# A change to a kernel

A Trainium2 kernel in raw Bass. Each change is traced through the code before it is run; then its result is given, and at the end why.

## The inputs

From the reference program:

~~~python
D_MODEL = 1024
BATCH = 1
SEQ = 256
DEPTH = 2
EPS = 1e-6
NEG_INF = -1e30
HEAD_DIM = 64
ATT_HEADS = 8
ATT_WIDTH = ATT_HEADS * HEAD_DIM
MOBA_BLOCK = 256
MOBA_TOPK = 3
MOBA_Q_CHUNK = 32
ROPE_THETA = 10000.0
CONV_WIDTH = 256
CONV_GROUPS = 4
CONV_KERNEL = 31
GLA_HEADS = 4
GLA_DK = 64
GLA_DV = 64
GLA_KWIDTH = GLA_HEADS * GLA_DK
GLA_VWIDTH = GLA_HEADS * GLA_DV
GLA_GATE_RANK = 16
GLA_TAU = 16.0
GLA_CHUNK = 64
MIX_WIDTH = ATT_WIDTH + CONV_WIDTH + GLA_VWIDTH
IN_WIDTH = 3 * ATT_WIDTH + 2 * CONV_WIDTH + 2 * GLA_KWIDTH + 2 * GLA_VWIDTH + GLA_GATE_RANK
D_FF = 2816
FFN_RES = 0.5
N_MOD = 9
DEPTH_2 = 4
N_MIXERS = 3
MEM_LEN = 256
DA_HEADS = 8
DA_QK_DIM = 64
DA_V_DIM = 2 * DA_QK_DIM
Q_BLOCK = 128
REL_BUCKETS = 32
REL_MAX_DIST = 128
HG_EXPAND = 128
HG_HEADS = D_MODEL // HG_EXPAND
HG_V_DIM = D_MODEL // HG_HEADS
HG_CHUNK = 64
SG_CHUNK = 128
SG_GROUPS = 8
SG_WIDTH = D_MODEL
SG_GROUP_DIM = SG_WIDTH // SG_GROUPS
CA_HEADS = 4
CA_HEAD_DIM = D_MODEL // CA_HEADS
def setup_inputs(seed=0):
    out = dict(first_inputs(seed))
    for name, value in second_inputs(seed + 1).items():
        if name != "x":
            out[name + "_2"] = value
    return out
def setup_inputs(seed=0):
    import zlib
    import numpy as np
    out = dict(_drawn_inputs(seed))
    spreads = {}
    factors = {'ffn1_norm': 2.807,
     'q_norm': 8.0,
     'k_norm': 8.0,
     'conv_b': 2.83,
     'conv_norm_g': 2.887,
     'conv_norm_b': 5.801,
     'gla_gate_b': 5.476,
     'gla_out_norm': 5.093,
     'ffn2_norm': 3.195,
     'norm_cross_2': 8.0,
     'norm_mem_2': 8.0,
     'norm_final_2': 2.819,
     'da_lk1_2': 3.573,
     'da_lk2_2': 6.297,
     'da_subln_2': 3.188,
     'hg_lower_bounds_2': 5.121,
     'hg_onorm_2': 6.033,
     'sg_vnorm_2': 8.0}
    for name, (base, spread) in spreads.items():
        noise = np.random.default_rng([zlib.crc32(name.encode()), seed]).standard_normal(out[name].shape)
        drawn = base * np.exp(spread * noise) if base else spread * noise
        out[name] = __import__('jax').numpy.asarray(drawn.astype(out[name].dtype))
    for name, factor in factors.items():
        out[name] = (out[name] * factor).astype(out[name].dtype)
    return out
~~~

## The kernel

This version passes the check below. Parts that the changes do not touch are left out, as marked.

~~~python
from contextlib import ExitStack
from itertools import chain, cycle
import numpy as np
import concourse.bass as bass
from concourse import mybir
F32 = mybir.dt.float32
F32R = mybir.dt.float32r
I32 = mybir.dt.int32
ALU = mybir.AluOpType
ACT = mybir.ActivationFunctionType
AX = mybir.AxisListType
P = 128
D = 1024
KT = D // P
# ... lines 15 to 23 left out
SLOTS = 4
UNIT = 2048
# ... lines 26 to 28 left out
ADA_BUFS = 4
# ... lines 30 to 118 left out
class Unit:
    def __init__(self, pos, slot, use, read, what, cols=256, token_major=False, bank=True, b=None):
        self.pos, self.slot, self.use, self.read, self.bank = pos, slot, use, read, bank
        self.what, self.cols, self.token_major = what, cols, token_major
        self.b = slot if b is None else b
class Plan:
# ... lines 125 to 139 left out
    def columns(self, w, c0, n, what, token_major=False, cols=256, bank=True):
        view = w.rearrange("(k p) m -> p k m", p=P)
        return [self.unit(view[:, :, c0 + 256 * i:c0 + 256 * i + cols], KT * cols, (what, i), cols, token_major, bank)
                for i in range(n)]
    def column(self, w, c0, what, i, b, token_major=False, cols=256, bank=True):
        view = w.rearrange("(k p) m -> p k m", p=P)
        return self.unit(view[:, :, c0 + 256 * i:c0 + 256 * i + cols], KT * cols, (what, i), cols, token_major, bank, b)
# ... lines 147 to 169 left out
def build(nc, a, out):
    ctx = ExitStack()
    with ctx:
        def sb(name, shape, dt=F32):
            return ctx.enter_context(nc.sbuf_tensor(name, shape, dt))
        def sem(name):
            return ctx.enter_context(nc.semaphore(name))
        raw = sb("raw", [P, SLOTS, UNIT])
# ... lines 178 to 205 left out
        W = sb("work", [P, 12860])
        ps = ctx.enter_context(nc.psum_tensor("ps", [P, 8, 512], F32))
        line = nc.dram_tensor("bias_line", (8, 384), F32, kind="Internal").ap()
        scratch = nc.dram_tensor("bias_rows", (P, 8, 384), F32, kind="Internal").ap()
        def const(name, rows=P):
            at, n = CONST[name]
            return con[0:rows, at:at + n]
        ident, ones, block = const("ident"), const("ones"), const("block")
        eps = const("eps")
        def col(name, i=0, n=1):
            tile, at = ROWS[name]
            return vec[:, VEC[tile] + at + i:VEC[tile] + at + i + n]
        def work(at, *dims):
            n = int(np.prod(dims))
            v = W[:, at:at + n]
            if len(dims) == 2:
                return v.rearrange("p (a b) -> p a b", a=dims[0])
            if len(dims) == 3:
                return v.rearrange("p (a b c) -> p a b c", a=dims[0], b=dims[1])
            return v
        norm_x = work(0, KT, S)
        silu_a, product = work(2048, 2, S), work(2560, 2, S)
        tok = work(2048, ST, D)
        tok_x = raw[:, 1, :].rearrange("p (t d) -> p t d", t=ST)
        tok_mem, mem = work(8192, ST, D), work(10240, KT, S)
        ada_acc, ada_raw = work(3584, 4, 256), work(4608, ADA_BUFS, KT, 256)
        rows = raw[:, 3, 0:512].rearrange("p (t c) -> p t c", t=4)
        conv_rows = raw[:, 3, 512:1024].rearrange("p (l c) -> p l c", l=DEPTH1)
        bucket = raw[:, 3, 1024:1408]
        bias_line = raw[:, 3, 1408:1792]
        bias_rows, bias_cols = raw[:, 3, 1792:1824], raw[:, 3, 1824:1832]
        lam_in, lb = work(3072, 4, P), work(3072, 16, KT)
        angle, turns = work(3072, S), work(3328, S)
        pos_i, turned_sin, turned_cos = cs[:, 0, :].bitcast(I32), cs[:, 1, :], cs[:, 0, :]
        mq, mk, mv = work(0, 4, S), work(1024, 4, S), work(2048, ST, 512)
        m_s, m_pt = work(3072, 2, 384), work(3840, 2, 384)
        conv_h, conv_acc = work(11776, 2, S + CONV_K - 1), work(12348, 2, S)
        m_sq, m_rs = work(4608, 512), work(5120, 512)
        m_t, m_rope = work(5632, 2, 512), work(6656, 512)
        c_q, c_k, c_f = work(7168, 2, S), work(7680, 2, S), work(8192, 2, S)
        c_v, c_r = work(8704, ST, S), work(9216, 2, S)
        c_A = work(9728, 4, 3 * P)
        gate_min, gate_abs, conv_sq = work(9728, 2, S), work(10240, 2, S), work(11776, 512)
        conv_y = work(11264, 2, S)
        c_g, conv_sig = work(8192, S), conv_y
        gate_sum, decay_in, growth_in, k_end = c_f, gate_abs, gate_min, c_f
        reset, intra = rstd[:, 1, :], rstd[:, 0, 0:P]
        decay = stat[:, :, 12:16]
        dq, dk, dv = work(0, KT, S), work(2048, KT, S), work(4096, ST, D)
        d_bias, d_s, d_pt = work(6144, 8, S), work(8192, 2, 2, 384), work(9728, 2, 384)
        d_sq, d_rs = work(10496, 512), work(11008, 512)
        hq, hk, hf, hv = work(0, KT, S), work(2048, KT, S), work(4096, KT, S), work(6144, ST, D)
        h_A = work(8192, 8, 3 * P)
        h_sq = work(4096, 4, 512)
        h_rs = [work(at, 512) for at in (11264, 11264, 3072, 3584)]
        h_gate = [work(at, 2, S) for at in (0, 512, 2048, 1024)]
        h_xv = [work(at, ST, 256) for at in (2560, 6144, 7168, 6656)]
        su, sv = work(0, KT, S), work(2048, ST, D)
        s_wT, s_bias, s_w, s_t = work(4096, 8, P), work(5120, 8, P), work(6144, 8, P), work(7168, 2, 512)
        s_junk = work(8192, D)
        s_xv = [work(at, ST, 256) for at in (6144, 6656, 10240, 10752)]
        xk_early = work(11776, 4, S)
        xk, xq, xv = work(2048, KT, S), work(4096, KT, S), work(6144, ST, D)
        x_p, x_pt = work(8192, 2, 512), work(9216, 2, 512)
        landed = [sem(f"unit_landed{i}") for i in range(SLOTS)]
        hi_done = [sem(f"unit_hi{i}") for i in range(SLOTS)]
        lo_done = [sem(f"unit_lo{i}") for i in range(SLOTS)]
        used = [sem(f"unit_used{i}") for i in range(SLOTS)]
        read = [sem(f"bank_read{i}") for i in range(SLOTS)]
        q = {n: sem(n) for n in (
            "const_in const_rest mem_in token_in rows_first rows_in misc_in line_out bias_out aux_in "
            "rows_turned misc_turned bias_mm vec_copied tok_turned tok_copied pro_v pro_s c_ready "
            "mem_turned mem_copied mem_sq mem_add mem_ss mem_ln mem_rs mem_t mem_hi mem_lo "
            "ada_sum ada_red ada_col "
            "ffn_out ffn_silu ffn_sr norm_sq norm_add norm_ss norm_ln norm_rs norm_gain norm_t norm_hi norm_lo "
            "ffn_hi ffn_lo ffn_scale x_new x_half sq_half "
            "gn_sq gn_ss gn_ln gn_rs gn_out rope_mm rope_cos rope_done "
            "gate_mm gate_s gate_v taps_v conv_mm conv_v conv_s conv_hi conv_lo "
            "scores_mm masked maxed exped scaled probs turned_mm turned values_mm values_hi values_lo "
            "level_mm level_up level_cp tree_mm tree_out tree_hi tree_lo "
            "gla_v gla_s gla_zero gla_mm gla_cp gla_tokens gla_out gla_hi gla_lo "
            "lower_done mix_f sgu_v sgu_s sgu_mm sgu_hi sgu_lo final_x final_mm final_c out_done").split()}
        ada_landed = [sem(f"ada_landed{i}") for i in range(ADA_BUFS)]
        class Lane:
            def __init__(self, name, steps):
                self.sem, self.steps = q[name], steps.split()
            @property
            def step(self):
                return self.sem, 1
            def at(self, i, name):
                return self.sem, i * len(self.steps) + self.steps.index(name) + 1
        PRO = Lane("pro_v", "vec vec_rest cols line cols_s lam_m lam_s pos ang sin_a sin_b sin_c sin_d sin_e sin_f sin cos_a cos_b "
                   "cos_c cos_d cos_e cos_f cos_g cos lam_d lam mx_a mx_b mx_c mx_d sum_a sum_b sum_c "
                   "inv e0 e1 lb_a lb lb_rest")
        GLA = Lane("gla_v", "ones reset below within intra sums k_in decay q_in k_end q_far k_far")
        FIRST_ROWS = ("c", "ffn1_norm", "ada_b0")
        LEVELS = 9
        LAM_INIT = [0.8 - 0.6 * float(np.exp(-0.3 * 3 * j)) for j in range(2)]
        DIFF_ORDER = (("dq", 0, 0), ("dk", 1, 0), ("dv", 2, 0), ("dq", 0, 1), ("dk", 1, 1), ("dv", 2, 1), ("dq", 0, 2),
                      ("dk", 1, 2), ("dv", 2, 2), ("dq", 0, 3), ("dk", 1, 3), ("dv", 2, 3))
        MIX_ORDER = (("conv_g", 1792, 0, 256), ("conv_a", 1536, 0, 256), ("c_g", 2960, 0, P), ("mq", 0, 0, 256),
                     ("mk", 512, 0, 256), ("mq", 0, 1, 256), ("mk", 512, 1, 256), ("mv", 1024, 0, 256),
                     ("c_k", 2304, 0, 256), ("c_q", 2048, 0, 256), ("mv", 1024, 1, 256), ("c_v", 2560, 0, 256),
                     ("c_r", 2816, 0, 256))
        LEAD = 5
        HGRN_ORDER = (("hf", 1, 0), ("hf", 1, 1), ("hq", 0, 0), ("hq", 0, 1), ("hq", 0, 2),
                      ("hq", 0, 3), ("hf", 1, 2), ("hf", 1, 3), ("hv", 2, 0), ("hv", 2, 1), ("hv", 2, 2),
                      ("hv", 2, 3), ("hgate", 3, 0), ("hgate", 3, 1), ("hgate", 3, 2), ("hxv", 4, 0),
                      ("hgate", 3, 3), ("hxv", 4, 1), ("hxv", 4, 2), ("hxv", 4, 3))
        H_FILL = (1, 1, 2, 1, 1, 2, 1, 1, 2, 1, 1, 1, 1, 1, 1, 1, 1, 2)
        H_DONE = [LEAD - 1 + sum(H_FILL[:g]) // 2 for g in range(len(H_FILL) + 1)]
        plan = Plan()
        stages = plan.stages
        tally = dict.fromkeys("add defer norm modnorm ffn gn heads masked pairs tree rope project out diff".split(), 0)
        def take(name, n=1):
            tally[name] += n
            return tally[name] - n
        last_use = [None]
        def norm(name, i, ready, bank, mod=None, source=None):
            st = Stage(kind="norm", i=take("norm"), gain=(name, KT * i), ready=ready, bank=bank, mod=mod,
                       source=source, free=last_use[0], pos=len(plan.stream), reads=list(plan.reads),
                       modnorm=take("modnorm", mod is not None))
            stages.append(st)
            return st
        def project(name, units, src="h", l=0):
            if src == "h":
                last_use[0] = units[-1]
            stages.append(Stage(kind="project", units=units, src=src, name=name, l=l, free=()))
            return units
        def out_project(w, mod=None, banks=None):
            units = [plan.column(w, 0, "out", n, banks[n] if banks else plan.slot) for n in range(4)]
            last_use[0] = units[-1]
            stages.append(Stage(kind="out", mixer=stages[-1], units=units, mod=mod, i=take("out")))
            return [(read[u.b], u.read + 1) for u in units]
        def ffn(w_in, w_out, mod=None, ada=None):
            st = plan.ffn(w_in, w_out)
            st.i, st.mod, st.ada = take("ffn"), mod, ada
            b = st.slots[1]
            last_use[0] = Unit(0, b, st.uses[b] + STEPS - 1, 0, None)
            stages.append(st)
            return [(q["x_new"], 4 * st.i + p + 1) for p in range(4)]
        stages.append(Stage(kind="prologue"))
        stages.append(Stage(kind="start"))
        ready = [(q["tok_copied"], p + 1) for p in range(4)]
        for l in range(DEPTH1):
            norm("ffn1_norm", l, ready, 2, mod=(l, 0))
            ready = ffn(a["ffn1_w_in"][l], a["ffn1_w_out"][l], mod=(l, 0), ada=((8, (4, 4) + 8 * (2,)), (52, 10 * (2,)))[l])
            norm("mix_norm", l, ready, 2, mod=(l, 1))
            w = a["mix_w_in"][l]
            units = [plan.column(w, c0, name, i, n % 3, token_major=name in ("mv", "c_v"), cols=cols, bank=name not in ("mq", "mk"))
                     for n, (name, c0, i, cols) in enumerate(MIX_ORDER)]
            last_use[0] = units[-1]
            stages.append(Stage(kind="mix1", l=l, units=units, last=units[-1], gn=take("gn", 5), heads=take("heads", 8),
                                masked=take("masked", 8), pairs=take("pairs", 4), rope=take("rope", 4),
                                reads=list(plan.reads)))
            mixed = stages[-1]
            ready = out_project(a["mix_w_out"][l], mod=(l, 1), banks=(1, 2, 0, 3))
            mixed.out = stages[-1]
            norm("ffn2_norm", l, ready, 4, mod=(l, 2))
            ready = ffn(a["ffn2_w_in"][l], a["ffn2_w_out"][l], mod=(l, 2), ada=(32, 10 * (2,)) if l == 0 else None)
        for i in range(DEPTH2):
            wkv = a["ca_w_kv_2"][i]
            pos = len(plan.stream)
            keys = plan.columns(wkv, 0, 2, "xk")
            st = norm("norm_mix_2", i, ready, 4)
            st.early, st.add, st.pos = True, take("add"), pos
# ... lines 372 to 393 left out
                                      token_major=at in (2, 4)) for name, at, n in HGRN_ORDER]
                st.reads = list(plan.reads)
                st.units = st.own
                st.by = {u.what: u for u in st.own}
                last_use[0] = st.by["hgate", 3]
                vunits = [st.by["hxv", n] for n in range(4)]
                stages.append(st)
                w_out = a["hg_w_out_2"][j]
            else:
                w = a["sg_w_in_2"][j]
                st = Stage(kind="sgu")
                st.own = plan.columns(w, 0, 1, "su") + plan.columns(w, D, 4, "sv", token_major=True)
                st.own += [plan.column(w, 0, "su", n, plan.slot) for n in (1, 2, 3)]
                st.gates, st.inner = st.own[:1] + st.own[5:], st.own[1:5]
                last_use[0] = st.own[-1]
                st.mem = vunits = plan.columns(wkv, D, 4, "sxv", token_major=True)
                st.units = st.own + st.mem
                stages.append(st)
                w_out = a["sg_w_out_2"][j]
            ready = out_project(w_out)
            pos = len(plan.stream)
            kunits = plan.columns(wkv, 512, 2, "xk2")
            st = norm("norm_cross_2", i, ready, 4)
            st.early, st.add, st.pos = True, take("add"), pos
            kunits = keys + project("cross", kunits, src="mem")
            stages[-1].late = st
            qunits = project("cross", plan.columns(a["ca_w_q_2"][i], 0, 4, "xq"))
            stages.append(Stage(kind="cross", units=kunits + vunits + qunits, last=qunits[-1], heads=take("heads", 4),
                                pairs=take("pairs", 4)))
            stages[-2].mixer = stages[-1]
            stages[-1].keys, stages[-1].queries, stages[-1].vals = kunits, qunits, vunits
            stages[-1].values = ([xv[:, :, 256 * h:256 * h + 256] for h in range(4)], h_xv, s_xv)[i % 3]
            ready = out_project(a["ca_w_o_2"][i])
            out_stage = stages[-1]
            out_stage.then = norm("norm_ffn_2", i, ready, 4)
            out_stage.then.defer, out_stage.then.add = take("defer"), take("add")
            ready = ffn(a["ffn_w_gu_2"][i], a["ffn_w_down_2"][i])
            stages[-1].defer, stages[-1].late = out_stage.then.defer, out_stage.then
        norm("norm_final_2", 0, ready, 2, source="final")
        stages.append(Stage(kind="final"))
        current = None
        for st in stages:
            if st.kind == "norm" and st.source is None:
                current = st.i
            st.h = current
        scaled_norms = [st for st in stages if st.kind == "norm" and st.defer is None]
        for turn, st in enumerate(scaled_norms):
            st.turn = turn
        n_norms = len(scaled_norms)
        n_stream = len(plan.stream)
        def all_read(units):
            need = {}
            for u in units:
                if u.bank:
                    need[u.b] = max(need.get(u.b, 0), u.read + 1)
            return [(read[s], n) for s, n in need.items()]
        def bank_read(u):
            return read[u.b], u.read + 1
        def product_of(u):
            return used[u.slot], u.use + 1
        def split_ahead(split):
            at = [0]
            last = {}
            def ahead(pos, far=AHEAD):
                while at[0] < n_stream and at[0] <= pos + far:
                    s, use, _, size = plan.stream[at[0]]
                    if last.get(s, -1) >= max(pos, 0):
                        return
                    split(s, use, size)
                    last[s] = at[0]
                    at[0] += 1
            return ahead
        def tiles4(v, cols, keep=slice(None)):
            return v.rearrange("p (c t) -> p c t", t=cols)[:, keep, :]
        def gate_parts(j):
            return (ghi[:, :, :], glo[:, :, :]) if j < STEPS - 1 else (fhi[:, 0:2, :], flo[:, 0:2, :])
        def ffn_pos(st, j):
            base = st.pos + 2 + 4 * (j - 1)
            return (st.pos, st.pos + 1, None, None) if j == 0 else (base, base + 1, base + 2, base + 3)
        def Lane_conv_s(l, k):
# ... lines 474 to 479 stand in the diff
        SG_V = SG_T = 4
        MIX_F = (0, 20)
        def mixer_tile(st, k):
            m = st.mixer
            if m.kind == "mix1":
                if k >= 6:
                    return q["gla_lo"], m.l + 1
                return (q["values_lo"], m.pairs + k + 1) if k < 4 else (q["conv_lo"], m.l + 1)
            if m.kind == "hgrn":
                return q["tree_lo"], tree_base(m.tree) + k // 2 + 1
            if m.kind == "sgu":
                return q["sgu_lo"], k // 2 + 1
            return q["values_lo"], m.pairs + k // 2 + 1
        def out_bank(st, n):
            b = st.units[n].b
            if st.mixer.kind == "mix1":
                return 6 if n == 3 else b
            taken = {"diff": (2, 3), "cross": (3,)}.get(st.mixer.kind, ())
            return 5 if n == 0 and b in taken else b
        def rows2(v):
            return v.rearrange("p (a b) -> p a b", a=2)
        def level_parts(v, m):
            return v.rearrange("p k (b h m) -> p (k b) h m", h=2, m=m)
        UPS = 1 + 3 * 7 - 1
        HALF = 4
        def half_tree(st, g):
            side, L = divmod(g, LEVELS)
            return st.tree + side, L, HALF * side
        def half_bank(tree, h, L):
            return 4 + 2 * ((LEVELS * tree + L) % 2) + h // 2
        block_ = ctx.enter_context(nc.Block())
        def flat(name):
            v = a[name]
            if len(v.shape) == 2:
                v = v.rearrange("a b -> (a b)")
            return v.rearrange("(r c) -> r c", c=P)
        def load_row(load, semaphore, name):
            tile, at = ROWS[name]
            if name in ("q_norm", "k_norm", "gla_out_norm"):
                for half in (0, HD):
                    load(semaphore, rows[at:at + DEPTH1, tile, half:half + HD], a[name])
            elif name.startswith("ada_b"):
                load(semaphore, rows[at:at + 72, tile, :],
                     a["ada_b"][int(name[-1])].rearrange("(r c) -> r c", c=P))
            else:
                src = flat(name)
                load(semaphore, rows[at:at + src.shape[0], tile, :], src)
        @block_.sync
        def _(sp):
            sent = [0]
            def load(semaphore, dst, src):
                sp.dma_start(dst, src).then_inc(semaphore, 16)
            def stream(upto):
                while sent[0] < min(upto, n_stream):
# ... lines 534 to 539 stand in the diff
                        sp.wait_ge(hi_done[s], use)
                    if use > 0:
                        sp.wait_ge(lo_done[s], use)
                    dst = raw[:, s, 0:size]
                    if size == D:
                        load(landed[s], dst, src)
                    else:
                        load(landed[s], dst.rearrange("p (k m) -> p k m", k=KT), src)
# ... lines 548 to 563 stand in the diff
                        ada(u)
                    stream(3)
                    for u in range(10, 12):
                        ada(u)
                    stream(5)
                    sp.wait_ge(*PRO.at(0, "line"))
                    load(q["line_out"], line, bias_line[0:8, :])
                elif st.kind == "ffn":
                    stream(st.pos + 2)
                    if st.ada:
                        u, per = st.ada
                        stream(st.pos + 2 + 4)
                        if st.i:
                            sp.wait_ge(q["norm_lo"], 8 * (st.h + 1))
                        for j in range(STEPS - 1):
                            stream(st.pos + 2 + 4 * (j + 1))
                            for n in range(per[j] if st.i or j else 0):
                                ada(u + n)
                            u += per[j]
                            if (st.i, j) == (0, 6):
                                c = a["constants"]
                                load(q["const_rest"], con[:, N_FIRST:], c[:, N_FIRST:N_RESIDENT])
                                sp.wait_ge(q["pro_s"], 1)
                                load(q["const_rest"], gate_w[112:128, :, :], a["gla_gate_w"].rearrange("l r c -> r l c"))
                    stream(st.pos + 2 + 4 * (STEPS - 1) + 2)
                elif st.kind in ("project", "mix1", "hgrn", "out", "diff", "sgu"):
                    if st.kind == "diff":
                        sp.wait_ge(q["ffn_lo"], STEPS * (3 + st.layer) + 1)
                        sp.wait_ge(q["bias_out"], 16)
                        src = bass.AP(tensor=scratch.tensor, offset=scratch.offset + P - 1,
                                      ap=[[8 * 384 - 1, P], [384, 8], [1, S]])
                        load(q["aux_in"], d_bias, src)
                    if st.kind == "sgu":
                        sp.wait_ge(q["ffn_lo"], STEPS * 5 + 1)
                        load(q["aux_in"], s_w, a["sg_w_s_2"][0].rearrange("g t s -> t g s"))
                        load(q["aux_in"], s_bias, a["sg_b_s_2"][0].partition_broadcast(P))
                    if st.kind == "out" and st.mixer.kind == "mix1" and st.mixer.l == 0:
                        sp.wait_ge(q["line_out"], 16)
                        load(q["bias_out"], scratch.rearrange("r h c -> r (h c)"),
                             line.rearrange("(o h) c -> o (h c)", o=1).broadcast_to([P, 8 * 384]))
                    stream(st.units[-1].pos + 1)
                elif st.kind == "final":
                    o = out.rearrange("o (t p) d -> p (o t) d", p=P)
                    for t in range(ST):
                        sp.wait_ge(q["final_c"], 4 * (t + 1))
                        load(q["out_done"], o[:, t:t + 1, :], tok[:, t:t + 1, :])
                    sp.wait_ge(q["out_done"], 16 * ST)
        @block_.gpsimd
        def _(pool):
            nc.gpsimd.memset(gate_w[96:128, :, :], 0.0).then_inc(q["pro_s"], 1)
            for l in range(DEPTH1):
                pool.wait_ge(*GLA.at(l, "k_end"))
                nc.gpsimd.memset(c_A, 0.0).then_inc(q["gla_zero"], 1)
            for s, use, _, size in plan.stream:
                if s in LO_ON_DVE:
                    continue
                pool.wait_ge(hi_done[s], use + 1)
                if use > 0:
                    pool.wait_ge(used[s], use)
                nc.gpsimd.tensor_tensor(wlo[:, s, 0:size], raw[:, s, 0:size], whi[:, s, 0:size].bitcast(F32),
                                        ALU.subtract).then_inc(lo_done[s], 1)
        @block_.scalar
        def _(act):
            f = nc.scalar.activation
            def round_hi(s, use, size):
                act.wait_ge(landed[s], 16 * (use + 1))
                if use > 0:
                    act.wait_ge(used[s], use)
                f(whi[:, s, 0:size], raw[:, s, 0:size], ACT.Copy).then_inc(hi_done[s], 1)
            ahead = split_ahead(round_hi)
            def prologue(st):
                def load(semaphore, dst, src):
                    nc.scalar.dma_start(dst, src).then_inc(semaphore, 16)
                load(q["const_in"], con[:, 0:N_FIRST], a["constants"][:, 0:N_FIRST])
                for name in FIRST_ROWS:
                    load_row(load, q["rows_first"], name)
                later = [name for name in ROWS if name not in FIRST_ROWS]
                for name in later[:4]:
                    load_row(load, q["rows_in"], name)
                act.wait_ge(*PRO.at(0, "vec"))
                f(silu_c[:, :], col("c", 0, KT), ACT.Silu).then_inc(q["c_ready"], 1)
                for name in later[4:]:
                    load_row(load, q["rows_in"], name)
                load(q["misc_in"], conv_rows[0:CONV_K], a["conv_w"].rearrange("l k c -> k l c"))
                load(q["misc_in"], bucket[0:BUCKETS + 1, :], a["constants"][0:BUCKETS + 1, N_RESIDENT:N_CONST])
                load(q["misc_in"], pos_i, a["positions"].partition_broadcast(P).rearrange("p a s -> p (a s)"))
                load(q["misc_in"], bias_rows[0:8, :], a["rel_bias_2"])
                for n, name in enumerate(("da_lq1_2", "da_lk1_2", "da_lq2_2", "da_lk2_2")):
                    load(q["misc_in"], lam_in[:, n, :],
# ... lines 653 to 680 left out
            def norm(st):
# ... lines 682 to 709 left out
                if st.free and st.source is None:
                    act.wait_ge(used[st.free.slot], st.free.use + 1)
# ... lines 712 to 1056 left out
            def cross(st):
# ... lines 1058 to 1062 left out
                def high(h):
                    act.wait_ge(q["values_mm"], st.heads + h + 1)
                    if h == 0:
                        act.wait_ge(used[st.last.slot], st.last.use + 1)
# ... lines 1067 to 1092 left out
        def _(dve):
            v = nc.vector
            stt, tt, ts = v.scalar_tensor_tensor, v.tensor_tensor, v.tensor_scalar
            def take_lo(s, use, size):
                if s not in LO_ON_DVE:
                    return
                dve.wait_ge(hi_done[s], use + 1)
                if use > 0:
                    dve.wait_ge(used[s], use)
                tt(wlo[:, s, 0:size], raw[:, s, 0:size], whi[:, s, 0:size].bitcast(F32),
# ... lines 1103 to 1116 left out
                pro("vec_rest", m)
                dve.wait_ge(q["misc_turned"], 1)
                for n in range(4):
                    v.tensor_copy(taps[:, n // 2, n % 2, :], ps[:, 1, 32 * n:32 * n + CONV_K])
                v.memset(bias_cols[BUCKETS:BUCKETS + 1, :], NEG)
                pro("cols", v.tensor_copy(bias_cols[0:BUCKETS, :], ps[0:BUCKETS, 1, 128:136]))
            def bias_and_lambda():
                dve.wait_ge(q["misc_turned"], 2)
                pro("line", v.tensor_copy(bias_line[0:8, :], ps[0:8, 7, 0:384]))
                pro("cols_s", ts(lam[:, 14:16], col("q_norm", 0, 2), 0.125, None, ALU.mult))
                tt(lam_in[:, 0, :], lam_in[:, 0, :], lam_in[:, 1, :], ALU.mult)
                pro("lam_m", tt(lam_in[:, 2, :], lam_in[:, 2, :], lam_in[:, 3, :], ALU.mult))
                v.tensor_reduce(lam[:, 4:6], rows2(lam_in[:, 0, :]), AX.X, ALU.add)
                pro("lam_s", v.tensor_reduce(lam[:, 6:8], rows2(lam_in[:, 2, :]), AX.X, ALU.add))
            def prologue(st):
                first_columns(st)
                ada_pair(2, 1)
                ada_pair(4, 0)
                other_columns(st)
            turn = 2 * np.pi
            t1 = 6.28125
            t2 = float(np.float32(np.round((turn - t1) * 2 ** 22) / 2 ** 22))
            t3 = float(turn - t1 - t2)
            magic = 1.5 * 2 ** 23
            def angles():
                pro("pos", v.tensor_copy(angle, pos_i))
                pro("ang", ts(angle, angle, const("freq"), None, ALU.mult))
            def whole_turns(name, shift):
                pro(name + "_a", ts(turns, angle, 1.0 / turn, shift, ALU.mult, ALU.add))
                pro(name + "_b", ts(turns, turns, magic, None, ALU.add))
                pro(name + "_c", ts(turns, turns, magic, None, ALU.subtract))
            def less_turns(name, dst):
                pro(name + "_d", stt(dst, turns, -t1, angle, ALU.mult, ALU.add))
                pro(name + "_e", stt(dst, turns, -t2, dst, ALU.mult, ALU.add))
                pro(name + "_f", stt(dst, turns, -t3, dst, ALU.mult, ALU.add))
            def bounded(name, dst, shift):
                if shift:
                    pro(name + "_g", ts(dst, dst, turn / 4, None, ALU.add))
                pro(name, ts(dst, dst, 3.1415925, -3.1415925, ALU.min, ALU.max))
            def mem_added():
                for p in range(1, 4):
                    dve.wait_ge(q["mem_sq"], p + 1)
                    if p > 1:
                        dve.wait_ge(q["mem_add"], p - 1)
                    tt(norm_x[:, 0:2, :], norm_x[:, 0:2, :], norm_x[:, 2 * p:2 * p + 2, :], ALU.add)\
                        .then_inc(q["mem_add"], 1)
            def mem_scaled():
                dve.wait_ge(q["mem_rs"], 1)
                for k in range(KT):
                    stt(mem[:, k, :], mem[:, k, :], col("norm_mem_2", k), rstd[:, 1, :], ALU.mult, ALU.mult)\
                        .then_inc(q["mem_t"], 1)
            def mem_low():
                for k in range(KT):
                    dve.wait_ge(q["mem_hi"], k + 1)
                    tt(mlo[:, k, :], mem[:, k, :], mhi[:, k, :].bitcast(F32), ALU.subtract).then_inc(q["mem_lo"], 1)
            def lambdas():
                dve.wait_ge(q["c_ready"], 4)
                pro("lam_d", tt(lam[:, 0:2], lam[:, 10:12], lam[:, 8:10], ALU.subtract))
                for j in range(2):
                    m = ts(lam[:, j:j + 1], lam[:, j:j + 1], -LAM_INIT[j], None, ALU.add)
                pro("lam", m)
                for j in range(2):
                    ts(lam[:, 12 + j:13 + j], col("da_subln_2", j), 1.0 - LAM_INIT[j], None, ALU.mult)
            def bounds_spread():
                bounds = col("hg_lower_bounds_2", 0, 32).rearrange("p (n k) -> p n k", n=4)
                pro("mx_a", tt(lb[:, 0, :], bounds[:, 0, :], bounds[:, 1, :], ALU.max))
                pro("mx_b", tt(lb[:, 0, :], lb[:, 0, :], bounds[:, 2, :], ALU.max))
                pro("mx_c", tt(lb[:, 0, :], lb[:, 0, :], bounds[:, 3, :], ALU.max))
                pro("mx_d", tt(lb[:, 4:8, :], bounds, lb[:, 0:1, :].broadcast_to([P, 4, KT]), ALU.subtract))
            def lower_bounds():
                dve.wait_ge(q["c_ready"], 5)
                pro("sum_a", tt(lb[:, 12, :], lb[:, 8, :], lb[:, 9, :], ALU.add))
                pro("sum_b", tt(lb[:, 12, :], lb[:, 12, :], lb[:, 10, :], ALU.add))
                pro("sum_c", tt(lb[:, 12, :], lb[:, 12, :], lb[:, 11, :], ALU.add))
                pro("inv", v.reciprocal(lb[:, 13, :], lb[:, 12, :]))
                pro("e0", tt(lb[:, 14, :], lb[:, 8, :], lb[:, 13, :], ALU.mult))
                pro("e1", tt(lb[:, 15, :], lb[:, 9, :], lb[:, 13, :], ALU.mult))
                pro("lb_a", tt(lower[:, 0, :], lb[:, 14, :], lb[:, 15, :], ALU.add))
                pro("lb", tt(lower[:, 0, :], lower[:, 0, :], lb[:, 14, :], ALU.subtract))
                pro("lb_rest", ts(lower[:, 1, :], lower[:, 0, :], -1.0, 1.0, ALU.mult, ALU.add))
            reduced = [0, 0]
            def ada_pair(u, s=0):
                for c in range(2):
                    dve.wait_ge(ada_landed[(u + c) % ADA_BUFS], 16 * ((u + c) // ADA_BUFS + 1))
                if reduced[s]:
                    dve.wait_ge(q["ada_red"], reduced[s])
# ... lines 1203 to 1209 stand in the diff
                            dve.wait_ge(q["ada_sum"], summed(u) + 2 * k + c - 1)
                            m = stt(acc, w, silu_c[:, k:k + 1], acc, ALU.mult, ALU.add)
                        m.then_inc(q["ada_sum"], 1)
            def ada_columns(u0, u1, batch, bank):
                dve.wait_ge(q["ada_red"], u1)
                for l in range(DEPTH1):
                    a0, a1 = max(2 * u0, 72 * l), min(2 * u1, 72 * (l + 1))
                    if a0 < a1:
                        m = tt(mods[:, a0:a1], ps[:, bank, a0:a1], col(f"ada_b{l}", a0 - 72 * l, a1 - a0), ALU.add)
                m.then_inc(q["ada_col"], 1)
                dve.wait_ge(q["ada_col"], batch)
            def start(st):
                ada_pair(6, 1)
                ahead(-1, 1)
                ada_columns(0, 8, 1, 3)
            def add_up(st):
                for p in range(1, 4 if st.add is not None else 1):
                    dve.wait_ge(q["norm_sq"], 4 * st.i + p + 1)
                    if p > 1:
                        dve.wait_ge(q["norm_add"], 3 * st.add + p - 1)
                    tt(norm_x[:, 0:2, :], norm_x[:, 0:2, :], norm_x[:, 2 * p:2 * p + 2, :], ALU.add)\
                        .then_inc(q["norm_add"], 1)
            def low_of_x(st, p):
                name, at = st.gain
                for k in (2 * p, 2 * p + 1):
                    dve.wait_ge(q["norm_hi"], 8 * st.i + k + 1)
                    stt(flo[:, k, :], x[:, k, :], col(name, at + k), fhi[:, k, :].bitcast(F32), ALU.mult, ALU.subtract)\
                        .then_inc(q["norm_lo"], 1)
            def norm(st):
                i = st.i
                if st.defer is not None:
                    low_of_x(st, 3)
                    add_up(st)
                    ahead(st.pos)
                    return
                add_up(st)
                if st.early:
                    ahead(st.pos)
                name, at = st.gain
                if st.mod is not None:
                    l, n = st.mod
                    sc = 72 * l + 8 * (3 * n + 1)
                    if st.turn > 0:
                        dve.wait_ge(q["norm_t"], 8 * st.turn)
                    stt(gain[:, :], mods[:, sc:sc + 8], 1.0, col(name, at, KT), ALU.add, ALU.mult)\
                        .then_inc(q["norm_gain"], 1)
                    dve.wait_ge(q["norm_gain"], st.modnorm + 1)
                dve.wait_ge(q["norm_rs"], i + 1)
                hi, lo = hhi, hlo
                def low(k):
                    shift = 0.0
                    if st.mod is not None:
                        c = 72 * l + 24 * n + k
                        shift = mods[:, c:c + 1]
                    dve.wait_ge(q["norm_hi"], 8 * i + k + 1)
                    stt(lo[:, k, :], norm_x[:, k, :], shift, hi[:, k, :].bitcast(F32), ALU.add, ALU.subtract)\
                        .then_inc(q["norm_lo"], 1)
                src = x
                for k in range(KT):
                    g = gain[:, k:k + 1] if st.mod is not None else col(name, at + k)
                    stt(norm_x[:, k, :], src[:, k, :], g, rstd[:, 1, :], ALU.mult, ALU.mult).then_inc(q["norm_t"], 1)
                    if k and st.source != "final":
                        low(k - 1)
                if st.source == "final":
                    return
                low(KT - 1)
                ahead(st.pos)
            def ffn(st):
                lo0 = STEPS * st.i
                A, B, _, O1 = st.slots
                for j in range(STEPS):
                    pa, pb, o0, o1 = ffn_pos(st, j)
                    ahead(pb if st.defer is None else pa)
                    if st.defer is not None:
                        n = STEPS * st.defer + j
                        dve.wait_ge(used[A], st.uses[A] + j + 1)
                        if j == 0:
                            dve.wait_ge(q["norm_rs"], st.late.i + 1)
                        if st.reads[B] + j > 0:
                            dve.wait_ge(read[B], st.reads[B] + j)
# ... lines 1290 to 1855 left out
        def _(pe):
# ... lines 1857 to 1860 left out
            def weights(u):
                pe.wait_ge(hi_done[u.slot], u.use + 1)
                pe.wait_ge(lo_done[u.slot], u.use + 1)
# ... lines 1864 to 1911 left out
            def ada_pair(u, s, bank):
                pe.wait_ge(q["ada_sum"], summed(u + 2))
                for c in range(2):
                    for t in range(2):
                        at = 2 * (u + c) + t
                        dst = ps[:, bank, at:at + 1] if isinstance(u, int) else ps[:, bank, bass.ds(at, 1)]
                        o = mm(dst, ada_acc[:, 2 * s + c, P * t:P * t + P], ones[:, 0:1], start=True, stop=True)
# ... lines 1919 to 2499 left out
~~~

## The check

Each version is built for the chip and then run in the instruction-level simulator with its race detector on. The run must end, and the outputs must be finite and agree with the reference within bounds. A version can fail by a data race, a semaphore race, a deadlock, NaN or inf, wrong values, a read of memory that it has not written, or a refusal by the build. The simulator fills memory that was never written with NaN and refuses most reads of bytes that still belong to an earlier tile. The race detector takes semaphore waits and drains, with what follows from them, as order. Queue order serves between TensorE's matmuls and transposes, except in the row-tile case below; on another engine it does not order a compute instruction's write after an earlier compute instruction's read, whatever the distance. It also counts as data races, when nothing orders them, two engines on one PSUM bank and 32-partition quadrant, reads included; two matmuls from different row tiles of one tiling mode into one bank and quadrant; and two Pool instructions in which different Q7 cores both read or both write the same 16 partitions, the cores being counted from each operand's start partition. A wait on an engine's compute instruction covers its earlier compute instructions. Most reads of SBUF or PSUM bytes last written under another tensor's name are refused, padding included.

## Change 1, to the kernel above

~~~diff
--- before.py
+++ after.py
@@ -474,6 +474,10 @@
             return q["conv_s"], 4 * l + k
         def tree_base(n):
             return n
+        def raw_of(u):
+            if u in (4, 5):
+                return raw[:, 2 * (u - 4), :].rearrange("p (k m) -> p k m", k=KT)
+            return ada_raw[:, u % ADA_BUFS]
         def summed(u):
             return 8 * u
         MEM_BANKS = (5, 7, 3, [st for st in stages if st.kind == "ffn"][3].slots[2])
@@ -534,6 +538,8 @@
                     s, use, src, size = plan.stream[sent[0]]
                     if use == 0 and s == 1:
                         sp.wait_ge(q["tok_turned"], 4)
+                    if use == 0 and s in (0, 2):
+                        sp.wait_ge(q["ada_sum"], summed(6))
                     if use == 0 and s == 3:
                         sp.wait_ge(q["line_out"], 16)
                     if use > 0:
@@ -548,16 +554,16 @@
                     sent[0] += 1
             def ada(u):
                 l, w = divmod(u, ADA_UNITS)
-                if u >= ADA_BUFS:
+                if u >= 6:
                     sp.wait_ge(q["ada_sum"], summed(2 * ((u - ADA_BUFS) // 2) + 2))
                 view = a["ada_w"][l].rearrange("(k p) m -> p k m", p=P)
-                load(ada_landed[u % ADA_BUFS], ada_raw[:, u % ADA_BUFS], view[:, :, 256 * w:256 * (w + 1)])
+                load(ada_landed[u % ADA_BUFS], raw_of(u), view[:, :, 256 * w:256 * (w + 1)])
             for st in stages:
                 if st.kind == "prologue":
-                    for u in range(ADA_BUFS):
+                    for u in range(6):
                         ada(u)
                     load(q["token_in"], tok_x, a["x"].rearrange("o (t p) d -> p (o t) d", p=P))
-                    for u in range(4, 8):
+                    for u in range(6, 8):
                         ada(u)
                     stream(2)
                     for u in range(8, 10):
@@ -1203,7 +1209,7 @@
                 reduced[s] = u + 2
                 for k in range(KT):
                     for c in range(2):
-                        w, acc = ada_raw[:, (u + c) % ADA_BUFS, k, :], ada_acc[:, 2 * s + c, :]
+                        w, acc = raw_of(u + c)[:, k, :], ada_acc[:, 2 * s + c, :]
                         if k == 0:
                             m = ts(acc, w, silu_c[:, 0:1], None, ALU.mult)
                         else:
~~~

### Trace

1. The diff, hunk by hunk.
   - Hunk 1 adds `raw_of(u)`: units 4 and 5 map to `raw[:, 0, :]` and `raw[:, 2, :]`, and every other unit to `ada_raw[:, u % ADA_BUFS]`.
   - Hunk 2 adds, in `stream`, a wait on `ada_sum` for `summed(6)` before the first load into slot 0 or 2.
   - Hunk 3 raises the threshold of the wait in `ada` from `u >= ADA_BUFS` (4) to `u >= 6`, and the load destination becomes `raw_of(u)`. The semaphore stays `ada_landed[u % ADA_BUFS]`.
   - In the prologue, `range(ADA_BUFS)` becomes `range(6)` and `range(4, 8)` becomes `range(6, 8)`, so units 4 and 5 are issued before the token load.
   - Hunk 4 makes the VectorE operand `raw_of(u + c)[:, k, :]`.

2. Shape and legality of the new operand. `raw` is `[P, SLOTS, UNIT]` with UNIT = 2048. `raw[:, 2 * (u - 4), :]` gives slot 0 for u = 4 and slot 2 for u = 5. The rearrange with k = 8 gives [128, 8, 256], which matches `view[:, :, 256 * w:256 * (w + 1)]` at [128, 8, 256]. The slice `[:, k, :]` is [128, 256] fp32 in SBUF at unit step, matching the `acc` slice of `ada_acc` (`work(3584, 4, 256)`). Both start at partition 0. This closes with no build objection, and no storage is added.

3. Do other early users occupy raw slots 0 and 2? The printed aliases are `tok_x = raw[:, 1, :]` and several views `raw[:, 3, ...]` (rows, conv_rows, bucket, bias_line, bias_rows, bias_cols). None falls in slot 0 or 2. The first weight loads into these slots come from `stream`, and step 5 tests them. `raw` has one tensor name throughout, so a name refusal does not arise.

4. Bytes of units 4 and 5 against their reader. VectorE pair u = 4 waits on `ada_landed[(u + c) % ADA_BUFS]` for `16 * ((u + c) // ADA_BUFS + 1)`, which is `ada_landed[0]` >= 32 and `ada_landed[1]` >= 32. By then two loads of 16 each have posted on each semaphore: units 0 and 4 on index 0, units 1 and 5 on index 1. The value 32 needs every increment of both, since the next load on index 0 is unit 8, which waits. The bytes of units 4 and 5 are therefore landed, and pair 4 is covered.

5. Overwrite of raw slots 0 and 2 by the weight stream. `summed(u)` is 8u, so `summed(6)` = 48. Each pair posts 8 × 2 = 16 increments on `ada_sum`: pair 0 reaches 16, pair 2 reaches 32, pair 4 reaches 48. The last read of slots 0 and 2 by pair 4 is in its k = 7 instructions, whose increments complete the 48. The new `sp.wait_ge(q["ada_sum"], summed(6))` stands in front of the first stream load there, and it closes the write-after-read.
   Can this wait hang? `stream(2)` comes after `ada(7)`. VectorE runs `ada_pair(4, 0)` in `prologue(st)`, and its landed counts come from loads that SP has already issued. The reduced-accumulator wait on `ada_red` depends on TensorE handling earlier sums, and the diff leaves it unchanged. The printed lines show no cycle through SP.

6. Units 6 and 7. For u = 6 the threshold is `summed(2 * ((6 - 4) // 2) + 2)` = `summed(4)` = 32. That is after pair 2 read `ada_raw[:, 2]` and `ada_raw[:, 3]`, so the overwrite is ordered. Pair 2 had waited for `ada_landed[2]` and `ada_landed[3]` at 16 before its reads, so the second loads on those two semaphores start only after the first wait was met. This place is sound.
   Units 8 and 9 wait for `summed(6)` = 48. Pair 4 has by then met its waits for 32 on indices 0 and 1, and pair 0's reads of `ada_raw` 0 and 1 are long done. Third loads on those semaphores are ordered too. Later units keep the old formula.

7. Does the same separation hold for units 4 and 5 against units 0 and 1? Before the change, `if u >= ADA_BUFS: sp.wait_ge(q["ada_sum"], summed(...))` made unit 4 wait for `summed(2)` = 16. That follows pair 0, which had waited for `ada_landed[0]` >= 16. Unit 4's increments could therefore not take part in that wait.
   After the change the prologue loop is `for u in range(6): ada(u)`, and `if u >= 6` is false for all six. SP issues, back to back:
   - u = 0 to `ada_landed[0]`, destination `ada_raw[:, 0]`
   - u = 1 to `ada_landed[1]`, destination `ada_raw[:, 1]`
   - u = 2 and 3 to indices 2 and 3
   - u = 4 to `ada_landed[0]`, destination `raw[:, 0]`
   - u = 5 to `ada_landed[1]`, destination `raw[:, 2]`

   No wait lies between u = 0 and u = 4. Two DMAs in flight now increment `ada_landed[0]`, and two increment `ada_landed[1]`.

8. Which wait is exposed? Pair 0's call is in omitted lines, but `ada_pair` itself is printed: with u = 0 it waits for `ada_landed[0]` >= 16 and `ada_landed[1]` >= 16. The `summed` arithmetic and the remaining pairs 2, 4, 6 require that pair to come first. Unit 0 contributes 16 increments and unit 4 another 16, so the value 16 can be made of, say, 12 from unit 0 and 4 from unit 4.
   Could issue order on the SP queue save it? The Trainium skill's DMA page states that completion is not FIFO per issuing engine. Each of the up to 16 SDMA engines posts its own +1, and two DMAs in flight sharing one semaphore let the later one's early completions fill the earlier one's count. Both loads spread over 128 partitions, so each uses all 16 engines, and a fast engine may finish its share of unit 4 before a slow engine finishes unit 0. Nothing else orders them: SP has no wait there, and VectorE has no other semaphore telling of unit 0. The suspicion stands.

9. What form does the failure take? The wait for 16 can be met by different increments, which is the definition of a semaphore race. The possible consequence is a stale read of `ada_raw[:, 0]`, but the ambiguous wait is the origin. It follows from program order and does not depend on timing, since the two DMAs are never ordered with the wait. The simulator might by timing deliver correct values, yet the detector looks at order.

10. Remaining place: `raw_of` on the VectorE side for other pairs. For u + c in {0..3, 6, 7, ...} it returns `ada_raw[:, u % ADA_BUFS]`, identical to the old operand. Unit 7 uses buffer 3, matching its load. No index mismatch appears.

11. Weighing. Data placement, reuse of slots 0 and 2, and later thresholds all close. The one fault is the dropped separation between the first and second loads on `ada_landed[0]` and `ada_landed[1]`, met at the first wait of pair 0 and present on every schedule. The forecast is a semaphore race on that wait, ahead of any data race or wrong value that could follow from it.

Verdict before the run: it fails with a semaphore race (chance of passing: 4 in 100).

### Result

The version failed with a semaphore race.

~~~text
SemaphoreRace: DVE (I-5317) waits for semaphore $225 ada_landed0 >= 16, which can be met by SP (I-52) (incremented it to 16) and also by SP (I-56) (incremented it to 32): on hardware the wait may pass after either.
~~~

## Trying a fix

Steps 7 and 8 found it: units 0 and 4 are SP (I-52) and SP (I-56), raising `ada_landed0` to 16 and 32 around the DVE (I-5317) wait for 16. Units 1 and 5 share index 1 likewise; separate semaphores keep the early loads.

~~~diff
--- before.py
+++ after.py
@@ -286,5 +286,5 @@
             "gla_v gla_s gla_zero gla_mm gla_cp gla_tokens gla_out gla_hi gla_lo "
             "lower_done mix_f sgu_v sgu_s sgu_mm sgu_hi sgu_lo final_x final_mm final_c out_done").split()}
-        ada_landed = [sem(f"ada_landed{i}") for i in range(ADA_BUFS)]
+        ada_landed = [sem(f"ada_landed{i}") for i in range(ADA_BUFS + 2)]
         class Lane:
             def __init__(self, name, steps):
@@ -479,4 +479,9 @@
                 return raw[:, 2 * (u - 4), :].rearrange("p (k m) -> p k m", k=KT)
             return ada_raw[:, u % ADA_BUFS]
+        def ada_arrival(u):
+            if u in (4, 5):
+                return ada_landed[u], 16
+            early = 1 if u > 5 and u % ADA_BUFS < 2 else 0
+            return ada_landed[u % ADA_BUFS], 16 * (u // ADA_BUFS + 1 - early)
         def summed(u):
             return 8 * u
@@ -558,5 +563,5 @@
                     sp.wait_ge(q["ada_sum"], summed(2 * ((u - ADA_BUFS) // 2) + 2))
                 view = a["ada_w"][l].rearrange("(k p) m -> p k m", p=P)
-                load(ada_landed[u % ADA_BUFS], raw_of(u), view[:, :, 256 * w:256 * (w + 1)])
+                load(ada_arrival(u)[0], raw_of(u), view[:, :, 256 * w:256 * (w + 1)])
             for st in stages:
                 if st.kind == "prologue":
@@ -1204,5 +1209,5 @@
             def ada_pair(u, s=0):
                 for c in range(2):
-                    dve.wait_ge(ada_landed[(u + c) % ADA_BUFS], 16 * ((u + c) // ADA_BUFS + 1))
+                    dve.wait_ge(*ada_arrival(u + c))
                 if reduced[s]:
                     dve.wait_ge(q["ada_red"], reduced[s])
~~~

Units 4 and 5 post alone on two new semaphores. Indices 0 and 1 next serve units 8 and 9, issued after `summed(6)`, and their pair waits for 32, so each count has one meaning. Units 6 and 7 keep their counts. Two more semaphores follow number 225, likely within 256. The remaining risk is a left-out use of `ada_landed`, or a hidden fault in the early use of slots 0 and 2, which looks small. Chance of passing: 88 in 100.

The patched version passed the check.

The run confirms that with `ada_arrival` no wait on `ada_landed` can be met by another load's increment; it was not run on a chip. The patch cures the fault and adds no wait. `raw_of`, `range(6)` and the `summed(6)` guard stay, and the cost is two semaphores. Units 1 and 5 are covered by the same helper, so the printed code shows no other place to mend.

## Why change 1 failed

A DMA's increment that a wait for another DMA did not count is safe only when it is ordered after the wait or after the increments that the wait counted. Before the change, unit 4 waited for `summed(2)` = 16, which pair 0 posts only after its own landing wait. The Trainium skill's DMA page asks for one semaphore per in-flight slot.

A chip is exposed too: by that page, unit 4's early engine completions can fill unit 0's count while part of `ada_raw[:, 0]` is stale. No run on a chip shows it.

The trace in hindsight. The verdict before the run was right. Steps 7 and 8 decided it, and the message confirms the semaphore and the value.

Recounted: pair sums of 16, 32 and 48, the thresholds 32 for units 6 and 7 and 48 for units 8 and 9, and the old threshold 16 for unit 4 all hold.

Step 3 closed on the printed aliases alone, step 5 took the `ada_red` progress from left-out code, and step 8 inferred pair 0's call. The patched version keeps `raw_of` and the `summed(6)` guard and passed, which settles the doubts of steps 3 and 5 under the check.

To carry over. When a prefetch is moved earlier by giving it a new buffer, check that it has a completion semaphore of its own, or that its increments are still ordered after the wait for the earlier load or after the increments which that wait counts: removing the wait for buffer reuse may remove the only thing that kept two DMAs off one semaphore.
